# A change to a kernel

A Trainium2 kernel in Tile. Each change is traced through the code before it is run; then its result is given, and at the end why.

## The inputs

From the reference program:

~~~python
D_MODEL = 1024
BATCH = 1
SEQ = 1024
DEPTH = 1
N_HEADS = 8
N_KV_HEADS = 2
HEAD_DIM = 64
WINDOW = 128
BLOCK = 128
ATTN_Q = N_HEADS * HEAD_DIM
ATTN_KV = N_KV_HEADS * HEAD_DIM
N_BUCKETS = 32
MAX_EXACT = N_BUCKETS // 2
MAX_DISTANCE = 128
GM_WIDTH = 512
GM_GROUPS = 4
GM_GROUP_DIM = GM_WIDTH // GM_GROUPS
GM_CHUNK = 128
IN_WIDTH = ATTN_Q + 2 * ATTN_KV + 2 * GM_WIDTH + 2 * D_MODEL
N_GROUPS = 4
EXPERTS_PER_GROUP = 8
N_EXPERTS = N_GROUPS * EXPERTS_PER_GROUP
TOP_K = 2
D_EXPERT = 512
MOE_BLOCK = 128
EPS = 1e-6
NEG = -1e30
kernel_name = 'hybrid_swa_gmlp_hmoe_adaln'
_drawn_inputs = setup_inputs
def setup_inputs(seed: int = 0) -> dict:
    key = jax.random.key(seed)
    ks = jax.random.split(key, 26)
    def nrm(k, shape, scale):
        return jax.random.normal(k, shape, jnp.float32) * scale
    L = DEPTH
    return {
        'x': nrm(ks[0], (BATCH, SEQ, D_MODEL), 1.0),
        'c': nrm(ks[1], (BATCH, D_MODEL), 1.0),
        'positions': jnp.broadcast_to(jnp.arange(SEQ, dtype=jnp.int32), (BATCH, SEQ)),
        'rel_bias': nrm(ks[2], (N_BUCKETS, N_HEADS), 0.5),
        'w_ada': nrm(ks[3], (L, D_MODEL, 6 * D_MODEL), D_MODEL ** -0.5),
        'b_ada': nrm(ks[4], (L, 6 * D_MODEL), 0.02),
        'norm1_g': 1.0 + nrm(ks[5], (L, D_MODEL), 0.02),
        'w_in': nrm(ks[6], (L, D_MODEL, IN_WIDTH), D_MODEL ** -0.5),
        'sinks': nrm(ks[7], (L, N_HEADS), 0.5),
        'gm_ln_g': 1.0 + nrm(ks[8], (L, GM_WIDTH), 0.02),
        'gm_ln_b': nrm(ks[9], (L, GM_WIDTH), 0.02),
        'gm_w_s': nrm(ks[10], (L, GM_GROUPS, GM_CHUNK, GM_CHUNK), GM_CHUNK ** -0.5),
        'gm_b_s': 1.0 + nrm(ks[11], (L, GM_GROUPS, GM_CHUNK), 0.02),
        'p_a': nrm(ks[12], (L, ATTN_Q, D_MODEL), ATTN_Q ** -0.5),
        'p_b': nrm(ks[13], (L, GM_WIDTH, D_MODEL), GM_WIDTH ** -0.5),
        'w_o': nrm(ks[14], (L, D_MODEL, D_MODEL), D_MODEL ** -0.5),
        'norm2_g': 1.0 + nrm(ks[15], (L, D_MODEL), 0.02),
        'w_router_g': nrm(ks[16], (L, D_MODEL, N_GROUPS), D_MODEL ** -0.5),
        'b_router_g': nrm(ks[17], (L, N_GROUPS), 0.01),
        'w_router_e': nrm(ks[18], (L, D_MODEL, N_EXPERTS), D_MODEL ** -0.5),
        'b_router_e': nrm(ks[19], (L, N_EXPERTS), 0.01),
        'w_gate': nrm(ks[20], (L, N_EXPERTS, D_MODEL, D_EXPERT), D_MODEL ** -0.5),
        'w_up': nrm(ks[21], (L, N_EXPERTS, D_MODEL, D_EXPERT), D_MODEL ** -0.5),
        'w_down': nrm(ks[22], (L, N_EXPERTS, D_EXPERT, D_MODEL), D_EXPERT ** -0.5),
        'final_g': 1.0 + nrm(ks[23], (D_MODEL,), 0.02),
    }
def setup_inputs(seed=0):
    import zlib
    import numpy as np
    out = dict(_drawn_inputs(seed))
    spreads = {}
    factors = {'sinks': 37.422,
     'gm_ln_g': 54.196,
     'gm_ln_b': 47.918,
     'gm_b_s': 33.557,
     'b_router_g': 52.989,
     'b_router_e': 23.293,
     'final_g': 25.107,
     'rel_bias': 4.708,
     'norm2_g': 7.633}
    for name, (base, spread) in spreads.items():
        noise = np.random.default_rng([zlib.crc32(name.encode()), seed]).standard_normal(out[name].shape)
        drawn = base * np.exp(spread * noise) if base else spread * noise
        out[name] = jnp.asarray(drawn.astype(out[name].dtype))
    for name, factor in factors.items():
        out[name] = (out[name] * factor).astype(out[name].dtype)
    return out
~~~

## The kernel

This version passes the check below. Parts that the changes do not touch are left out, as marked.

~~~python
import math
from contextlib import ExitStack
import numpy as np
import concourse.bass as bass
import concourse.tile as tile
from concourse import mybir
from concourse.bass import ds
from concourse._compat import with_exitstack
F32 = mybir.dt.float32
F32R = mybir.dt.float32r
BF16 = mybir.dt.bfloat16
I32 = mybir.dt.int32
U32 = mybir.dt.uint32
AF = mybir.ActivationFunctionType
OP = mybir.AluOpType
AX = mybir.AxisListType
P = 128
D = 1024
T = 1024
HT = 512
NEG = -1e30
EPS = 1e-6
NE = 32
FE = 512
NO = 32
# ... lines 26 to 33 stand in the diff
    n = np.maximum(np.asarray(n), 0)
    nf = np.maximum(n, 1).astype(np.float32)
    large = 16 + (np.log(nf / np.float32(16)) / np.float32(math.log(8.0)) * np.float32(16)).astype(np.int32)
    return np.where(n < 16, n, np.minimum(large, 31))
BUCKETS = _bucket(np.arange(129))
THRESHOLDS = [int(np.argmax(BUCKETS >= i)) for i in range(1, 32)]
class Ring:
    def __init__(self, bufs):
        self.bufs, self.items, self.tiles, self.issued = bufs, [], {}, 0
# ... lines 43 to 52 left out
class Jobs:
# ... lines 54 to 58 left out
    def hook(self, i, fn):
        self.jobs[i][2].append(fn)
# ... lines 61 to 72 left out
def block_kernel(ctx: ExitStack, tc: tile.TileContext, x, c, positions, rel_bias, w_ada, b_ada,
# ... lines 74 to 79 left out
    PE, DVE, ACT, POOL, SP = nc.tensor, nc.vector, nc.scalar, nc.gpsimd, nc.sync
    def f(ap):
        return ap.bitcast(F32)
    keep = ctx.enter_context(tc.tile_pool(name="keep", bufs=1))
    big = ctx.enter_context(tc.tile_pool(name="big", bufs=7))
# ... lines 85 to 87 left out
    def nm(s):
        uid[0] += 1
        return f"{s}_{uid[0]}"
    def bigt(shape, dt=F32):
        return big.tile([P] + shape, dt, name=nm("big"), tag="big")
    def bank(shape=(512,)):
        return psum.tile([P] + list(shape), F32, name=nm("ps"), tag="ps")
# ... lines 95 to 97 left out
        PE.matmul(ps, lh, rh, start=start, stop=False)
        PE.matmul(ps, lh, rl, start=False, stop=False)
        PE.matmul(ps, ll, rh, start=False, stop=stop)
    biasd = dram.tile([9, P * 3072], F32, name="biasd")
    zd = dram.tile([2 * T, D], F32, name="zd")
    h2d = dram.tile([T, D], F32, name="h2d")
    jp = keep.tile([P, P], I32, name="jp")
    POOL.iota(jp, pattern=[[1, P]], base=0, channel_multiplier=-1)
    ident = keep.tile([P, P], F32, name="ident")
    DVE.tensor_scalar(ident, jp, 0.0, None, op0=OP.is_equal)
# ... lines 108 to 112 left out
    rc = keep.tile([P, 8, 2, 2], I32, name="rc")
    iota_c = keep.tile([P, 4], I32, name="iota_c")
# ... lines 115 to 127 left out
    NT = NE + len(more)
    tok_s = keep.tile([P, 4], I32, name="tok_s")
    ord_i = keep.tile([1, NE], I32, name="ord_i")
    ovf_i = keep.tile([1, NO], I32, name="ovf_i")
    tot_i = keep.tile([1, 1], I32, name="tot_i")
# ... lines 133 to 142 left out
    blk = keep.tile([P, 4, NT], F32, name="blk")
    prow_i = keep.tile([P, 2], I32, name="prow_i")
# ... lines 145 to 151 left out
    for g in range(4):
        for r in range(7):
            for b, n in enumerate(PLAN[g][r]):
                at = NE + more.index((g, r)) if b else 4 + 7 * g + r
                col = slice(at, at + 1)
# ... lines 157 to 161 left out
    def rsqrt(pool, v, n, scale):
        t = pool.tile([P, 3, n], F32, name=nm("rsq"), tag="rsq")
        y, a, h = t[:, 0], t[:, 1], t[:, 2]
        DVE.tensor_scalar(a, v, scale, EPS, op0=OP.mult, op1=OP.add)
        DVE.tensor_scalar(h, v, -0.5 * scale, -0.5 * EPS, op0=OP.mult, op1=OP.add)
        DVE.tensor_scalar(a.bitcast(I32), a.bitcast(I32), 1, None, op0=OP.arith_shift_right)
        DVE.tensor_scalar(y.bitcast(I32), a.bitcast(I32), -1.0, float(MAGIC), op0=OP.mult, op1=OP.add)
# ... lines 169 to 180 left out
    sm = p1.enter_context(tc.tile_pool(name="p1sm", bufs=2))
    tri_b = pc.tile([P, P], BF16, name="tri_b")
    DVE.tensor_scalar(tri_b, jp, 0.0, None, op0=OP.is_gt)
    ones_b = keep.tile([P, P], BF16, name="ones_b")
    DVE.memset(ones_b, 1.0)
    wide = sm.tile([P, 512], BF16, name="wide", tag="ht")
# ... lines 187 to 189 left out
    iota_i = keep.tile([P, P], I32, name="iota_i")
    POOL.iota(iota_i, pattern=[[1, P]], base=0, channel_multiplier=0)
    iota_u = pc.tile([P, NE], U32, name="iota_u")
    POOL.iota(iota_u, pattern=[[1, NE]], base=0, channel_multiplier=0)
    ebase = pc.tile([1, NE], BF16, name="ebase")
    DVE.tensor_scalar(ebase, iota_i[0:1, 0:NE], 1024.0, None, op0=OP.mult)
    raw_ada = {}
    def load_ada_q(i):
        t = bigt([8, 2, 256])
        for k0, k1 in ((0, 6), (6, 8)):
            for w, c0 in ((0, D), (1, 0)):
# ... lines 201 to 204 left out
    def load_x(h):
        t = bigt([4, D])
# ... lines 207 to 210 left out
    def acc_init(c0):
        a = sm.tile([P, 512], F32, name=nm("acc"), tag="acc", bufs=2)
# ... lines 213 to 238 left out
    pos2 = pc.tile([93, 2, 11], I32, name="pos2")
    rb = pc.tile([P, 32, 8], F32, name="rb")
    def first_loads():
        for a, b, row in ((0, 8, c), (8, 16, norm1_g), (16, 32, b_ada[:, 0:2 * D]), (32, 40, norm2_g),
                          (40, 44, gm_ln_g), (44, 48, gm_ln_b)):
            ACT.dma_start(c32[a:b], row.rearrange("o (k p) -> (o k) p", p=P))
# ... lines 245 to 265 left out
        DVE.tensor_scalar(cs, cs, 0.5, 0.5, op0=OP.mult, op1=OP.add)
# ... lines 267 to 284 left out
        DVE.tensor_scalar(tmp, src, 16, None, op0=OP.arith_shift_right)
        DVE.tensor_copy(hi, tmp)
        DVE.tensor_scalar(tmp, src, 65535, None, op0=OP.bitwise_and)
# ... lines 288 to 302 left out
    def bias_general():
        posflag = nc.values_load(flag_i[0:1, 0:1], min_val=0, max_val=1)
        with tc.If(posflag > 0):
# ... lines 306 to 314 left out
            with tc.For_i(0, 8, 1) as b:
                gA = bigt([16, 256])
                bt = gA[:, 0:8].rearrange("p a b -> p (a b)")
                kh, kl, dh, dl, wr, bk, tm = (gA[:, 8 + i] for i in range(7))
# ... lines 319 to 385 left out
        return DVE.tensor_tensor(lo, src, f(hi), op=OP.subtract)
    def split_piece(raw):
        hi = hl.tile([P] + list(raw.shape[1:]), F32R, name=nm("hi"), tag="hi")
# ... lines 389 to 391 left out
    R = {}
    hT, qT, KH, VV, UV, Y, M = {}, {}, {}, {}, {}, {}, {}
    def x_sq(h, i):
        if i == 0:
            R["ss", h] = sm.tile([P, 4], F32, name=nm("ss"), tag="ss")
        junk = xw.tile([P, D], F32, name=nm("junk"), tag="xw")
        ACT.activation(junk, xh[h][:, i], AF.Square, accum_out=R["ss", h][:, i:i + 1])
    def x_norm(h, i0, n):
        t = xh[h]
        ss = R["ss", h]
# ... lines 402 to 411 left out
        ps = bank()
# ... lines 413 to 416 left out
        ps = xps.pop((h, k))
        ht = sm.tile([P, HT], F32, name=nm("ht"), tag="ht")
        ACT.activation(ht, ps, AF.Identity, bias=sh1c[:, k:k + 1], scale=Gc[:, k:k + 1])
# ... lines 420 to 436 left out
    def ada_cols(i):
        raw, a = raw_ada.pop(i), R.pop(("acc", i))
        ps = bank((2, 2))
        s = slice(2 * i, 2 * i + 2)
        for w in range(2):
            for d in range(2):
                sl = slice(d * P, d * P + P)
# ... lines 444 to 513 left out
        ps = bank((4, P))
# ... lines 515 to 568 left out
        hi = sm.tile([P, 2, 512], F32R, name=nm("pth"), tag="ra", bufs=1)
# ... lines 570 to 577 left out
    def attn_pv(h, b, g):
        r = A_.pop(("pt", h, b, g))
        ps = bank()
# ... lines 581 to 584 left out
        oc = sm.tile([64, 512], F32, name=nm("oc"), tag="oc", bufs=1)
        ACT.copy(oc, ps[64:128])
        o = sm.tile([P, 2, P], F32, name=nm("o"), tag="o", bufs=2)
        pv = ps[0:64].rearrange("p (a e n) -> p e a n", a=2, e=2)
        ov = oc.rearrange("p (a e n) -> p e a n", a=2, e=2)
        DVE.tensor_tensor(o[0:64], pv[:, 0], ov[:, 0], op=OP.add)
        DVE.tensor_tensor(o[64:128], pv[:, 1], ov[:, 1], op=OP.add)
# ... lines 592 to 601 left out
    def gv_jobs(h, pi, ri):
        banks = []
        for kk in range(0, 8, 2):
# ... lines 605 to 607 left out
            def mm(kk=kk, slot=slot):
# ... lines 609 to 611 left out
                for tt in range(4):
                    for q in range(2):
                        k = kk + q
                        sl = slice(tt * P, tt * P + P)
                        mm3(banks[tt][:, 0:256], hT[h][0][:, k, sl], hT[h][1][:, k, sl], hi[:, q], lo[:, q],
# ... lines 617 to 623 left out
    def gm_ln(h):
        v = UV[h][1]
        mv = sm.tile([P, 4, 2], F32, name=nm("mv"), tag="mv")
        rs = sm.tile([P, 4], F32, name=nm("rs"), tag="rs")
        for tt in range(4):
            bst = sm.tile([P, 6], F32, name=nm("bst"), tag="bst")
# ... lines 630 to 632 left out
        rsqrt(sm, rs, 4, 1.0)
# ... lines 634 to 637 left out
        ps = bank((4, P))
# ... lines 639 to 642 left out
    def gm_sv(h, g):
        u, v = UV[h]
        bsr = R["bs"]
        ps = bank((4, P))
        for tt in range(4):
            PE.matmul(ps[:, tt], v[:, tt, g * P:g * P + P], wsT[:, g], start=True, stop=True)
        t = sm.tile([P, 4, P], F32, name=nm("ht"), tag="ht")
# ... lines 650 to 665 left out
    def pab_jobs(h, dp, ri):
# ... lines 667 to 688 left out
        def evb():
            for s in range(2):
# ... lines 691 to 693 left out
                for i, m in enumerate(M[h]):
# ... lines 695 to 706 left out
    cum = keep.tile([P, 2, NE], BF16, name="cum")
    X1 = {}
    def x1_part(t, n, ps):
        sl = slice(512 * n, 512 * n + 512)
        tm = sm.tile([P, 512], F32, name=nm("ht"), tag="ht")
        DVE.tensor_tensor(tm, ps, RW[0][:, sl], op=OP.mult)
        DVE.tensor_tensor(X1[t][:, sl], X1[t][:, sl], tm, op=OP.add)
        if n == 0:
            R["sq", t] = sm.tile([P, 2], F32, name=nm("sq"), tag="sq", bufs=4)
        ACT.activation(tm, X1[t][:, sl], AF.Square, accum_out=R["sq", t][:, n:n + 1])
    def r_setup():
        ps = bank()
# ... lines 719 to 721 left out
        DVE.tensor_tensor(wr, wr, g2c.unsqueeze(2).to_broadcast([P, 8, 40]), op=OP.mult)
# ... lines 723 to 725 left out
        ps = bank((4, P))
# ... lines 727 to 729 left out
    def r_pre(t, n):
        if n == 0:
            R["h", t] = xw.tile([P, D], F32, name=nm("h2"), tag="xw")
        sl = slice(512 * n, 512 * n + 512)
        POOL.tensor_tensor(R["h", t].rearrange("t (j p) -> t p j", j=8)[:, 64 * n:64 * n + 64],
                           X1[t][:, sl].rearrange("t (p j) -> t p j", j=8),
                           RW[2][:, sl].rearrange("t (p j) -> t p j", j=8), op=OP.mult)
    def r_sq(t):
        sq, ss = R.pop(("sq", t)), sm.tile([P, 1], F32, name=nm("rs"), tag="rs")
        DVE.tensor_tensor(ss, sq[:, 0:1], sq[:, 1:2], op=OP.add)
        rsqrt(sm, ss, 1, 1.0 / D)
        R["rs", t] = ss
    def r_logit(t):
        h2T = R.pop(("T", t))
        ps = bank()
        for k in range(8):
            PE.matmul(ps[:, 0:40], h2T[:, k], wr[:, k], start=(k == 0), stop=(k == 7))
        lg = sm.tile([P, 40], F32, name=nm("lg"), tag="lg")
        DVE.scalar_tensor_tensor(lg, ps[:, 0:40], R["rs", t], brt, op0=OP.mult, op1=OP.add)
        gm = sm.tile([P, 8], F32, name=nm("gm"), tag="gm")
        gi = sm.tile([P, 8], U32, name=nm("gi"), tag="gi")
        DVE.max(gm, lg[:, 0:8])
        DVE.max_index(gi, gm, lg[:, 0:8])
        pen = sm.tile([P, 4], F32, name=nm("pen"), tag="pen")
        DVE.tensor_tensor(pen, iota_u[:, 0:4], gi[:, 0:1].to_broadcast([P, 4]), op=OP.not_equal)
        le = sm.tile([P, 4, 8], F32, name=nm("le"), tag="le")
# ... lines 756 to 758 left out
        ei = sm.tile([P, 8], U32, name=nm("ei"), tag="ei")
        DVE.max(mx8[:, t], lef)
        DVE.max_index(ei, mx8[:, t], lef)
        oh = sm.tile([P, 2, NE], F32, name=nm("oh"), tag="oh")
        DVE.tensor_tensor(oh, iota_u.unsqueeze(1).to_broadcast([P, 2, NE]),
                          ei[:, 0:2].unsqueeze(2).to_broadcast([P, 2, NE]), op=OP.is_equal)
        Mb = sm.tile([P, NE], BF16, name=nm("Mb"), tag="Mb")
# ... lines 766 to 768 left out
    def r_rank(t):
        oh, Mb = R.pop(("oh", t))
        ps = bank()
        PE.matmul(ps[:, 0:NE], ones_b[0:1, :], ebase, start=True, stop=False)
        if t:
            PE.matmul(ps[:, 0:NE], ones_b, cum[:, t % 2], start=False, stop=False)
        PE.matmul(ps[:, 0:NE], tri_b, Mb, start=False, stop=True)
        sf = sm.tile([P, 2], F32, name=nm("sf"), tag="sf")
        jk = sm.tile([P, 2, NE], F32, name=nm("jk"), tag="jk")
        for k in range(2):
            DVE.scalar_tensor_tensor(jk[:, k], ps[:, 0:NE], 1.0, oh[:, k], op0=OP.mult, op1=OP.mult,
                                     accum_out=sf[:, k:k + 1])
        si = sm.tile([P, 2], I32, name=nm("si"), tag="si")
        DVE.tensor_copy(si, sf)
        DVE.tensor_scalar(rc[:, t, 0], si, 127, None, op0=OP.bitwise_and)
# ... lines 784 to 786 left out
        else:
            DVE.tensor_copy(cum[:, 1], Mb)
    def r_store(t):
        h2, x1, ss = R.pop(("h", t)), X1[t], R["rs", t]
        rows = slice(t * P, t * P + P)
        hv = h2.rearrange("t (j p) -> t j p", j=8)
        DVE.scalar_tensor_tensor(hv, hv, ss, RW[1].rearrange("t (p j) -> t j p", j=8), op0=OP.mult, op1=OP.add)
        R["h2d"] = POOL.dma_start(h2d[rows, :], h2)
        POOL.dma_start(zd[rows, :], x1)
    def ranks(eng, pool, t, iota):
        A = pool.tile([P, 2, P], F32, name=nm("tA"), tag="tA")
        eng.tensor_tensor(A, iota.unsqueeze(1).to_broadcast([P, 2, P]),
                          rc[:, t, 0].unsqueeze(2).to_broadcast([P, 2, P]), op=OP.is_equal)
        return A
    def one_hots(eng, pool, t, cols, n):
        A = ranks(eng, pool, t, iota_i)
        C = pool.tile([P, 2, n], F32, name=nm("tC"), tag="tC")
        eng.tensor_tensor(C, cols.unsqueeze(1).to_broadcast([P, 2, n]),
                          rc[:, t, 1].unsqueeze(2).to_broadcast([P, 2, n]), op=OP.is_equal)
        return A, C
    def to_ids(pool, ids, ps, n):
        tk = pool.tile([P, n], F32, name=nm("tk"), tag="tk")
        DVE.tensor_scalar(tk, ps, 0.0, float(4 * T + 1), op0=OP.is_equal, op1=OP.mult)
        return DVE.scalar_tensor_tensor(ids, ps, -1.0, tk, op0=OP.add, op1=OP.add)
    def tab_tok(t):
        if t == 0:
            R["tab"] = bank()
        ps = R["tab"][:, 0:4]
        A, C = one_hots(DVE, sm, t, iota_c, 4)
        DVE.tensor_tensor(C, C, tid1[:, t:t + 1].unsqueeze(1).to_broadcast([P, 2, 4]), op=OP.mult)
        for k in range(2):
            PE.matmul(ps, A[:, k], C[:, k], start=(t == 0 and k == 0), stop=(t == 7 and k == 1))
        if t == 7:
            R["ids"] = to_ids(sm, tok_s, ps, 4)
# ... lines 821 to 826 left out
    def gm_weights():
        ws = R["ws"]
        msk = sm.tile([P, P], F32, name="msk", tag="acc", bufs=2)
        DVE.tensor_scalar(msk, jp, 0.0, None, op0=OP.is_le)
        DVE.tensor_tensor(ws, ws, msk.unsqueeze(1).to_broadcast([P, 4, P]), op=OP.mult)
    def gm_trans():
        ws = R["ws"]
        ps = bank((4, P))
# ... lines 835 to 927 left out
    def later_chunk(c0):
# ... lines 929 to 939 left out
        def mm():
# ... lines 941 to 944 left out
            w, o = divmod(c0, D)
# ... lines 946 to 955 left out
            sl = slice(o, o + 512)
            row = sm.tile([1, 512], F32, name=nm("ht"), tag="ht")
            if w == 2:
                SP.dma_start(row, norm2_g[:, sl])
                DVE.scalar_tensor_tensor(row, ps[0:1], 1.0, row, op0=OP.add, op1=OP.mult)
            else:
                DVE.tensor_copy(row, ps[0:1])
            POOL.dma_start(rowd[w][:, sl], row)
        return [split_a, split_b, (split_c, mm)]
    def half(h):
# ... lines 966 to 968 left out
        first = len(jobs.jobs)
        ada = [2 * D + 512 * i for i in range(4)] if h == 0 else [5 * D, 5 * D + 512]
        for pi in range(2):
            j = gv_jobs(h, pi, ring.add(w_full(1280 + 256 * pi)))
            if pi == 0:
                jobs.hook(first, R["v"])
# ... lines 975 to 995 left out
        span = ja - first - 1
# ... lines 997 to 1006 left out
        for x_, kind, u in sorted(ev, reverse=True):
            pos = first + 1 + int(x_ * span / (n + 1.6))
            jobs.jobs[pos][2].insert(0, lambda kind=kind, u=u: step(kind, u))
    def wo_stream(h):
        def xl():
            t = bigt([4, D])
# ... lines 1013 to 1069 left out
        for d, fn in ((0, both(r_pre)), (0, r_sq), (0, both(r_tr)), (1, r_store), (2, r_logit), (4, r_rank)):
# ... lines 1071 to 1078 left out
    def wo_pass(n, tiles, skew=0):
        banks, slots, js = {}, [{} for _ in range(8)], []
# ... lines 1081 to 1109 left out
        jobs.hook(js[j], lambda i=i: (r_pre(i, 0), r_tr(i, 0)))
    for i, at in ((4, (1, 2, 4, 5, 7)), (5, (2, 3, 5, 6, 8))):
        for j, fn in zip(at, (lambda t: r_tr(t, 1), r_logit, r_rank, tab_tok, r_store)):
            jobs.hook(w2[j], lambda fn=fn, i=i: fn(i))
    for fn in (lambda t: r_tr(t, 1), r_store, r_logit, r_rank, tab_tok):
# ... lines 1115 to 1118 left out
    for i, j in enumerate((w0[0], w0[3], w0[6], w1[3], w2[0])):
        jobs.hook(j, lambda i=i: ring2.upto(i))
    ring2 = Ring(7)
    jobs2 = Jobs(2)
# ... lines 1123 to 1128 left out
    for i in range(7):
        for g in range(4):
            r = TURNS[g][i]
            blocks = [slot(g, r)] + [NE + j for j, x_ in enumerate(more) if x_ == (g, r)]
# ... lines 1133 to 1137 left out
    def expert_reg(c, eng):
        if (c, eng) not in regs:
            regs[c, eng] = eng.value_load(ord_i[0:1, c:c + 1], min_val=0, max_val=NE - 1)
# ... lines 1141 to 1145 left out
    def w2_load(c, w, down, parts=1, eng=SP):
        def load():
            t = bigt([4, D] if down else [8, FE])
            th = t.rearrange("p (h j) n -> p h (j n)", h=2 if down else 1)
            if late:
                src = parts_of(w[8 * c], down)
                for i in range(2):
                    if late["stage"] == 0 and i == 1:
                        gather(flat[0])
                    with tc.issue_after(R["gather" if late["stage"] or i else "h2d"].ins):
                        at = (slice(None), i) if down else (slice(None), 0, slice(i * 4 * HT, (i + 1) * 4 * HT))
                        POOL.dma_start(th[at], src[at])
# ... lines 1158 to 1163 left out
            if parts == 1:
                eng.dma_start(th, src)
            else:
                n = th.shape[2] * 2 // parts
# ... lines 1168 to 1173 left out
    def parts(i):
        return P // rows_of.get(i, P)
    def in_parts(ap, q):
        return ap if q == 1 else ap.rearrange("t (h n) -> (t h) n", h=q)
    def fetch(t, src, idx, q=1):
        return POOL.indirect_dma_start(out=t[:, 0:D // q], out_offset=None, in_=in_parts(src, q),
                                       in_offset=bass.IndirectOffsetOnAxis(ap=idx, axis=0),
                                       bounds_check=src.shape[0] * q - 1, oob_is_err=False)
    def put(dst, idx, t, q=1, **kw):
        return POOL.indirect_dma_start(out=in_parts(dst, q), out_offset=bass.IndirectOffsetOnAxis(ap=idx, axis=0),
                                       in_=t[:, 0:D // q], in_offset=None, bounds_check=dst.shape[0] * q - 1,
                                       oob_is_err=False, **kw)
    def gather(i, idx=None):
        t = wk.tile([P, D], F32, name=nm("xg"), tag="xg")
        R["gather"] = fetch(t, h2d, IDX[i][0] if idx is None else idx, parts(i))
        XG[i] = t
    Z, writes, reads = {}, [], []
    def z_get(i):
        z = wk.tile([P, D], F32, name=nm("z"), tag="z")
        g_ = fetch(z, zd, IDX[i][1], parts(i))
        for j, other in writes:
            if group[j] != group[i] or any(i in u and j in u for u in units):
                tc.declare_no_dep(g_.ins, other.ins, reason="a token's two experts are of one group")
        reads.append(g_)
        Z[i] = z
    def z_put(i, z):
        p_ = put(zd, IDX[i][2], z, parts(i))
        for j, other in writes:
            tc.declare_no_dep(p_.ins, other.ins, reason="a token has one first expert")
        for other in reads:
            tc.declare_no_dep(p_.ins, other.ins, reason="the second expert reads after the first has written")
        writes.append((i, p_))
    outs = []
    def o_put(i, y):
        p_ = put(out, IDX[i][3], y, parts(i))
        for other in outs:
            tc.declare_no_dep(p_.ins, other.ins, reason="a token has one second expert")
        outs.append(p_)
    def x_t(i):
        xg = XG.pop(i)
        q = parts(i)
        xg = xg[:, 0:D // q].rearrange("t (j p) -> t j p", j=8 // q)
# ... lines 1216 to 1224 left out
        hi = wk.tile([P, 8, P], F32R, name=nm("xTh"), tag="xTh")
# ... lines 1226 to 1233 left out
        hi = h2p.tile([P] + list(raw.shape[1:]), F32R, name=nm("hi"), tag="hi")
# ... lines 1235 to 1237 left out
    def gu_jobs(cs_, key, ri):
        js = []
        whole = any(rows_of[c] == P for c in cs_)
        for kk in range(0, 8, 2):
# ... lines 1242 to 1245 left out
            def mm(kk=kk, slot=slot):
                raw = ring2.get(ri)
                for c in cs_:
# ... lines 1249 to 1259 left out
            js.append(jobs2.add(split if whole else None, mm))
        return js
    def side(c, ps, xt, i, w, inner, start, stop):
        n, q = rows_of[c], parts(c)
# ... lines 1264 to 1269 left out
    def d_mm(cs_, kk, raw, hi=None, lo=None):
        for c in cs_:
# ... lines 1272 to 1280 left out
            for n in range(2):
                sl = slice(512 * n, 512 * n + 512)
                mm3(PS[c, "d"][n], ah[:, kk], al[:, kk], hi[:, sl], lo[:, sl], kk == 0, kk == 3)
    def d_jobs(cs_, ri):
        whole = any(rows_of[c] == P for c in cs_)
        for kk in range(4):
# ... lines 1287 to 1289 left out
            def mm(kk=kk, slot=slot):
                d_mm(cs_, kk, ring2.get(ri), *slot.get("p", ()))
            j = jobs2.add(split if whole else None, mm)
        return j
    def silu(i):
        n = FE // parts(i)
        s = wk.tile([P, FE], F32, name=nm("sl"), tag="sl")[:, 0:n]
# ... lines 1297 to 1301 left out
    def a_t(i):
        s = R.pop(("s", i))
        q = parts(i)
# ... lines 1305 to 1314 left out
        ps = bank((4, P))
        for k in range(4):
            PE.transpose(ps[:, k], s[:, k // 2, k % 2], ident)
        hi = wk.tile([P, 4, P], F32R, name=nm("aTh"), tag="aTh")
# ... lines 1319 to 1321 left out
    def y_part(i, w):
        q = parts(i)
        y = (bigt([D]) if i == "x" else wk.tile([P, D], F32, name=nm("y"), tag="y", bufs=YB))[:, 0:D // q]
        ps = PS.pop((i, "d"))
        for n, b in enumerate(ps if q == 1 else [ps]):
# ... lines 1327 to 1329 left out
                    DVE.scalar_tensor_tensor(y[pt], b[pt], w[pt], G2[1][pt, HT * e:HT * e + HT], op0=OP.mult, op1=OP.mult)
                continue
            sl = slice(HT * n, min(HT * n + HT, D // q))
            DVE.scalar_tensor_tensor(y[:, sl], b[:, 0:sl.stop - sl.start], w, G2[q][:, sl], op0=OP.mult, op1=OP.mult)
        return y
    def y_out(i):
        q = parts(i)
# ... lines 1337 to 1348 stand in the diff
            DVE.tensor_copy(ss, ps[:, 0:1])
        rsqrt(wk, ss, 1, 1.0 / D)
        if q == 2:
            for e in range(2):
                pt = slice(64 * e, 64 * e + 64)
                DVE.scalar_tensor_tensor(y[pt], z[pt], ss[pt], FG[1][pt, HT * e:HT * e + HT], op0=OP.mult, op1=OP.mult)
            return
        DVE.scalar_tensor_tensor(y, z, ss, FG[q], op0=OP.mult, op1=OP.mult)
    def each(fn, cs_):
        for c in cs_:
            fn(c)
    def ahead(i):
        def fn():
# ... lines 1362 to 1365 left out
        return fn
    i = 0
    for u, cs_ in enumerate(units):
        jg = gu_jobs(cs_, "g", ring2.add(w2_load(cs_[0], w_gate, False)))
        jobs2.hook(jg[-1], lambda cs_=cs_: each(silu, cs_))
        jd = jg[-1]
        if u:
            pv = units[u - 1]
            jobs2.hook(jg[0], lambda pv=pv: each(a_t, pv))
            jd = d_jobs(pv, ring2.add(w2_load(pv[0], w_down, True)))
# ... lines 1376 to 1382 stand in the diff
            jobs2.hook(ju[-2], ahead(i + 1))
        i += len(cs_)
        if u + 1 < NE and len(units[u + 1]) == 2:
# ... lines 1386 to 1392 stand in the diff
    h2p = p2.enter_context(tc.tile_pool(name="p2hl", bufs=HB, reuse_waits="tile"))
    wk = p2.enter_context(tc.tile_pool(name="p2wk", bufs=2, reuse_waits="tile"))
    G2 = {q: wk.tile([P, D // q], F32, name=f"g2_{q}", bufs=1) for q in (1, 4)}
    FG = {q: wk.tile([P, D // q], F32, name=f"fg_{q}", bufs=1) for q in (1, 4)}
    fold = wk.tile([P, 2, P], F32, name="fold", bufs=1)
    for j, n in ((0, 64), (1, 32)):
        DVE.tensor_scalar(fold[:, j].bitcast(I32), jp, n - 1, None, op0=OP.bitwise_and)
        DVE.tensor_scalar(fold[:, j], fold[:, j].bitcast(I32), 0.0, None, op0=OP.is_equal)
    rows_i = wk.tile([P, 4, NT], I32, name="rows_i", bufs=1)
    w_sb = wk.tile([P, NT], F32, name="w_sb", bufs=1)
    for c in flat:
        IDX[c] = [rows_i[:, k, c:c + 1] for k in range(4)]
        if c < 4:
            IDX[c][0] = IDX[c][1] = tok_s[:, c:c + 1]
        WGT[c] = w_sb[:, c:c + 1]
    for tag in ("xg", "z"):
        for i in range(2):
            t = wk.tile([P, D], F32, name=nm(tag), tag=tag)
            ACT.copy(t, zcol.to_broadcast([P, D]))
# ... lines 1412 to 1422 left out
        DVE.tensor_reduce(pg, lgs, axis=AX.X, op=OP.add)
        DVE.tensor_scalar(den, e21, 1.0, None, op0=OP.add)
        DVE.tensor_tensor(den, den, pg, op=OP.mult)
        DVE.reciprocal(wts[:, :, 0], den)
        DVE.tensor_tensor(wts[:, :, 1], wts[:, :, 0], e21, op=OP.mult)
    cols = wk.tile([P, NT], I32, name="cols", bufs=1)
    def row(n):
        return wk.tile([P, 4, n], F32, name=nm("ol"), bufs=1)
    def fl(ap):
        return ap.rearrange("p a b c -> p (a b c)" if len(ap.shape) == 4 else "p a b -> p (a b)")
    key, cap = row(8), row(8)
    def order_list():
        pc_ = bank()
        PE.matmul(pc_[:, 0:NE], ones_b, cum[:, 0], start=True, stop=True)
        E, S, top, rank, sel, at, r8 = row(8), row(8), row(1), row(1), row(4), row(8), row(8)
        b3 = wk.tile([P, FE], F32, name=nm("sl"), tag="sl")[:, 0:256].rearrange("p (a b c) -> p a b c", a=4, b=8)
        b4 = wk.tile([P, FE], F32, name=nm("sl"), tag="sl")[:, 0:128].rearrange("p (a b c) -> p a b c", a=4, b=8)
        DVE.scalar_tensor_tensor(fl(key), pc_[:, 0:NE], 32.0, fl(tie), op0=OP.mult, op1=OP.add)
        DVE.tensor_reduce(top, key, axis=AX.X, op=OP.max)
        DVE.tensor_tensor(b3, key.unsqueeze(2).to_broadcast([P, 4, 8, 8]), key.unsqueeze(3).to_broadcast([P, 4, 8, 8]),
                          op=OP.is_gt)
        DVE.tensor_reduce(r8, b3, axis=AX.X, op=OP.add)
        DVE.tensor_tensor(sel, fl(top).unsqueeze(1).to_broadcast([P, 4, 4]), top.to_broadcast([P, 4, 4]), op=OP.is_gt)
        DVE.tensor_reduce(rank, sel, axis=AX.X, op=OP.add)
        DVE.tensor_tensor(sel, gid.unsqueeze(2).to_broadcast([P, 4, 4]),
                          fl(rank).unsqueeze(1).to_broadcast([P, 4, 4]), op=OP.is_equal)
        DVE.tensor_tensor(b3, place.unsqueeze(1).unsqueeze(3).to_broadcast([P, 4, 8, 8]),
                          r8.unsqueeze(2).to_broadcast([P, 4, 8, 8]), op=OP.is_equal)
        DVE.tensor_tensor(b3, b3, eid.unsqueeze(2).to_broadcast([P, 4, 8, 8]), op=OP.mult)
        DVE.tensor_reduce(S, b3, axis=AX.X, op=OP.add)
        DVE.tensor_tensor(b4, sel.unsqueeze(2).to_broadcast([P, 4, 8, 4]),
                          S.rearrange("p g l -> p l g").unsqueeze(1).to_broadcast([P, 4, 8, 4]), op=OP.mult)
        DVE.tensor_reduce(E, b4, axis=AX.X, op=OP.add)
        oi = ord_i[:, 4:NE].rearrange("p (g r) -> p g r", g=4)
        DVE.tensor_copy(oi, E[0:1, :, 0:7])
        DVE.tensor_scalar(cols[:, 4:NE].rearrange("p (g r) -> p g r", g=4), E[:, :, 0:7], 8.0, None, op0=OP.mult)
        DVE.tensor_copy(cols[:, 0:4], iota_c)
        for j, (g, r) in enumerate(more):
            DVE.tensor_scalar(cols[:, NE + j:NE + j + 1], E[:, g, r:r + 1], 8.0, 1.0, op0=OP.mult, op1=OP.add)
        DVE.tensor_tensor(b4, rank.unsqueeze(3).to_broadcast([P, 4, 8, 4]),
                          gid.unsqueeze(1).unsqueeze(1).to_broadcast([P, 4, 8, 4]), op=OP.is_equal)
        DVE.tensor_tensor(b4, b4, room.rearrange("p g r -> p r g").unsqueeze(1).to_broadcast([P, 4, 8, 4]), op=OP.mult)
        DVE.tensor_reduce(at, b4, axis=AX.X, op=OP.add)
        DVE.tensor_tensor(b3, place.unsqueeze(1).unsqueeze(1).to_broadcast([P, 4, 8, 8]),
                          r8.unsqueeze(3).to_broadcast([P, 4, 8, 8]), op=OP.is_equal)
        DVE.tensor_tensor(b3, b3, at.unsqueeze(2).to_broadcast([P, 4, 8, 8]), op=OP.mult)
        DVE.tensor_reduce(cap, b3, axis=AX.X, op=OP.add)
    done_f = row(8)
    def left():
        pc_ = bank()
        PE.matmul(pc_[:, 0:NE], ones_b, cum[:, 0], start=True, stop=True)
        nbi = wk.tile([P, NE], I32, name="nbi", bufs=1)
# ... lines 1475 to 1477 left out
        DVE.tensor_scalar(nbi, nbi, 7, None, op0=OP.arith_shift_right)
        DVE.tensor_copy(fl(done_f), nbi)
        DVE.tensor_scalar(nbi, pc_[:, 0:NE], 127.0, None, op0=OP.add)
        DVE.tensor_scalar(nbi, nbi, 7, None, op0=OP.arith_shift_right)
        DVE.tensor_copy(nb, nbi)
        DVE.tensor_tensor(nb, nb, fl(done_f), op=OP.subtract)
        DVE.tensor_tensor(fl(cap), pc_[:, 0:NE], fl(cap), op=OP.is_gt)
        DVE.tensor_tensor(nb, nb, fl(cap), op=OP.mult)
        DVE.tensor_reduce(tot, nb[0:1], axis=AX.X, op=OP.add)
        DVE.tensor_copy(tot_i, tot)
    inm = wk.tile([P, 8, 2], F32, name="inm", bufs=1)
    pay = wk.tile([P, 8, 2], F32, name="pay", bufs=1)
    def visits():
        e_, w_ = (wk.tile([P, D], F32, name=nm("z"), tag="z")[:, 0:16 * NT].rearrange("p (t k c) -> p t k c", t=8, k=2)
                  for _ in range(2))
        pos = wk.tile([P, 8, 2], F32, name="pos", bufs=1)
        def const(k):
            return blk[:, k].unsqueeze(1).unsqueeze(1).to_broadcast([P, 8, 2, NT])
        DVE.tensor_tensor(e_, rc[:, :, 1].unsqueeze(3).to_broadcast([P, 8, 2, NT]),
                          cols.unsqueeze(1).unsqueeze(1).to_broadcast([P, 8, 2, NT]), op=OP.is_equal)
        DVE.tensor_tensor(w_, e_, const(0), op=OP.mult)
        DVE.tensor_reduce(pos, w_, axis=AX.X, op=OP.add)
        DVE.tensor_tensor(w_, e_, const(1), op=OP.mult)
        DVE.tensor_reduce(inm, w_, axis=AX.X, op=OP.add)
# ... lines 1502 to 1510 left out
    def table(t, cols, n):
        if t == 0:
            R["rest"] = bank()
        ps = R["rest"][:, 0:2 * n]
        A, C = one_hots(DVE, wk, t, cols, n)
# ... lines 1516 to 1518 left out
        for k in range(2):
            PE.matmul(ps, A[:, k], V[:, k].rearrange("p a b -> p (a b)"), start=(t == 0 and k == 0),
                      stop=(t == 7 and k == 1))
        return ps.rearrange("p (a n) -> p a n", a=2)
    def decode(v, n):
        tok = wk.tile([P, n], F32, name=nm("tk"), tag="tk")
        DVE.tensor_scalar(tok, v, 0.0, float(4 * T), op0=OP.is_equal, op1=OP.mult)
        DVE.scalar_tensor_tensor(tok, v, -1.0, tok, op0=OP.add, op1=OP.add)
        DVE.tensor_scalar(v, v, 1.5 * T, None, op0=OP.is_gt)
        DVE.scalar_tensor_tensor(tok, v, -2.0 * T, tok, op0=OP.mult, op1=OP.add)
        return tok
    def rows_table():
        ps, tv = R["rest"][:, 0:2 * NT].rearrange("p (a n) -> p a n", a=2), wk.tile([P, 2, NT], F32, name="tv", bufs=1)
        first, tm = wk.tile([P, 2, NT], F32, name="first", bufs=1), wk.tile([P, NT], F32, name="tm", bufs=1)
        DVE.tensor_copy(tv, ps)
        for j, n in ((0, 64), (1, 32)):
            pf = bank()[:, 0:2 * NT].rearrange("p (a n) -> p a n", a=2)
            DVE.tensor_scalar(first, tv, R["low"][:, j:j + 1], None, op0=OP.mult)
            PE.matmul(pf, fold[:, j], first, start=True, stop=True)
            for c in flat:
                if rows_of[c] == n:
                    R.setdefault(("seg", n), []).append(c)
            seg = sorted(R["seg", n])
            while seg:
                e = 1
                while e < len(seg) and seg[e] == seg[0] + e:
                    e += 1
                sl = slice(seg[0], seg[0] + e)
                DVE.tensor_copy(tv[:, :, sl], pf[:, :, sl])
                seg = seg[e:]
        DVE.tensor_copy(w_sb, tv[:, 0])
        sec, q, part = tv[:, 1], blk[:, 2], blk[:, 3]
        tok = decode(sec, NT)
        DVE.tensor_tensor(tok, tok, q, op=OP.mult)
        DVE.tensor_tensor(tok, tok, part, op=OP.add)
        DVE.tensor_copy(rows_i[:, 0], tok)
        DVE.tensor_tensor(sec, sec, q, op=OP.mult)
        DVE.scalar_tensor_tensor(rows_i[:, 1], sec, float(T), tok, op0=OP.mult, op1=OP.add)
        DVE.scalar_tensor_tensor(tm, q, float(T), tok, op0=OP.mult, op1=OP.add)
        DVE.scalar_tensor_tensor(rows_i[:, 2], sec, float(4 * T), tm, op0=OP.mult, op1=OP.add)
        DVE.tensor_tensor(sec, q, sec, op=OP.subtract)
# ... lines 1560 to 1562 left out
    def spread(dst):
        for n in range(2):
            sl, ps = slice(512 * n, 512 * n + 512), bank()
            PE.matmul(ps, ones[0:1, :], dst[1][0:1, sl], start=True, stop=True)
            ACT.copy(dst[1][:, sl], ps)
        for q in (4,):
            n = P // q
            for e in range(q):
                POOL.tensor_copy(dst[q][n * e:n * e + n], dst[1][n * e:n * e + n, D // q * e:D // q * e + D // q])
# ... lines 1572 to 1578 left out
    jobs2.hook(2, lambda: spread(G2))
    jobs2.hook(3, combine_weights)
    jobs2.hook(4, visits)
    jobs2.hook(5, lambda: spread(FG))
    for t in range(8):
        jobs2.hook(7 + t, lambda t=t: table(t, cols, NT))
    jobs2.hook(14, rows_table)
    jobs2.hook(100, left)
    jobs2.run()
    nover = nc.values_load(tot_i[0:1, 0:1], min_val=0, max_val=NO - 1)
    with tc.If(nover > 0):
        cums, other = wk.tile([P, NE], F32, name="cums", bufs=1), wk.tile([P, NE], F32, name="other", bufs=1)
        DVE.tensor_copy(cums, fl(key))
        for d in (1, 2, 4, 8, 16):
            DVE.tensor_copy(other[:, 0:d], cums[:, 0:d])
            DVE.tensor_tensor(other[:, d:], cums[:, d:], cums[:, 0:NE - d], op=OP.add)
            cums, other = other, cums
        oe = wk.tile([P, 4], F32, name="oe", bufs=1)
        DVE.tensor_scalar(other, cums, prow, None, op0=OP.is_le)
        DVE.tensor_reduce(oe[:, 0:1], other, axis=AX.X, op=OP.add)
        DVE.tensor_tensor(other, other, cums, op=OP.mult)
        DVE.tensor_reduce(oe[:, 1:2], other, axis=AX.X, op=OP.max)
        DVE.scalar_tensor_tensor(oe[:, 2:3], oe[:, 0:1], 8.0, prow, op0=OP.mult, op1=OP.add)
        DVE.tensor_tensor(oe[:, 2:3], oe[:, 2:3], oe[:, 1:2], op=OP.subtract)
        DVE.scalar_tensor_tensor(other, fl(eid), oe[:, 0:1], fl(done_f), op0=OP.is_equal, op1=OP.mult,
                                 accum_out=oe[:, 3:4])
        DVE.tensor_tensor(oe[:, 2:3], oe[:, 2:3], oe[:, 3:4], op=OP.add)
        DVE.tensor_scalar(oe[:, 0:1], oe[:, 0:1], float(NE - 1), None, op0=OP.min)
# ... lines 1607 to 1612 left out
        ov_i = wk.tile([P, 2, NO], I32, name="ov_i", bufs=1)
# ... lines 1614 to 1617 left out
        DVE.tensor_tensor(pay, pay, off, op=OP.mult)
        DVE.tensor_tensor(wts, wts, off, op=OP.mult)
# ... lines 1620 to 1627 left out
        with tc.For_i(0, nover, 1) as s:
            er = SP.value_load(ovf_i[0:1, ds(s, 1)], min_val=0, max_val=NE - 1)
            ia = wk.tile([P, 2], I32, name="ia", bufs=1)
# ... lines 1631 to 1635 left out
            for w, down in ((w_gate, False), (w_up, False), (w_down, True)):
                t = bigt([4, D] if down else [8, FE])
# ... lines 1638 to 1655 left out
            for kk in range(4):
                wh, wl = split2(raws[2][:, kk])
                for n in range(2):
                    sl = slice(512 * n, 512 * n + 512)
                    mm3(PS[X, "d"][n], ah[:, kk], al[:, kk], wh[:, sl], wl[:, sl], kk == 0, kk == 3)
            put(zd, ia[:, 1:2], y_part(X, wa), compute_op=OP.add)
        fin = wk.tile([P, 3, 8], F32, name="fin", bufs=1)
        fin_i = wk.tile([P, 2, 8], I32, name="fin_i", bufs=1)
        DVE.tensor_tensor(fin[:, 1], inm[:, :, 0], inm[:, :, 1], op=OP.mult)
        DVE.tensor_tensor(fin[:, 0], inm[:, :, 0], inm[:, :, 1], op=OP.max)
        DVE.tensor_scalar(fin[:, 2], tid1, -1.0, None, op0=OP.add)
        DVE.scalar_tensor_tensor(fin_i[:, 0], fin[:, 0], float(T), fin[:, 2], op0=OP.mult, op1=OP.add)
        DVE.scalar_tensor_tensor(fin_i[:, 1], fin[:, 1], float(4 * T), fin[:, 2], op0=OP.mult, op1=OP.add)
# ... lines 1669 to 1675 stand in the diff
        'gm_w_s', 'gm_b_s', 'p_a', 'p_b', 'w_o', 'norm2_g', 'w_router_g', 'b_router_g', 'w_router_e',
        'b_router_e', 'w_gate', 'w_up', 'w_down', 'final_g']
_OUTS = [((1, T, D), 'float32')]
def build(inputs):
    import concourse.bacc as _bacc
    nc = _bacc.Bacc("TRN2", target_bir_lowering=False, num_devices=1)
# ... lines 1682 to 1686 left out
    for i, (shape, dtype) in enumerate(_OUTS):
# ... lines 1688 to 1697 left out
~~~

## The check

Each version is built for the chip and then run in the instruction-level simulator with its race detector on. The run must end, and the outputs must be finite and agree with the reference within bounds. A version can fail by a data race, a semaphore race, a deadlock, NaN or inf, wrong values, a read of memory that it has not written, or a refusal by the build. The simulator fills memory that was never written with NaN and refuses most reads of bytes that still belong to an earlier tile. Tile gives a tile its slot at its first write; tiles of one tag take their slots in the order in which the code first writes them, while other ready work may be reordered; a deadlock over slots is found when the kernel is built.

## Change 1, to the kernel above

~~~diff
--- before.py
+++ after.py
@@ -26,8 +26,8 @@
 YB, HB = 1, 3
 PLAN = (((128, 128), (128,), (128,), (128,), (128,), (64,), (64,)),
         ((128, 64), (128,), (128,), (64,), (64,), (32,), (32,)),
-        ((128,), (128,), (64,), (64,), (32,), (32,), (32,)),
-        ((128,), (128,), (64,), (64,), (64,), (64,), (32,)))
+        ((128,), (128,), (64,), (64,), (64,), (64,), (32,)),
+        ((128,), (128,), (64,), (64,), (32,), (32,), (32,)))
 TURNS = ((5, 1, 0, 2, 6, 3, 4), (1, 3, 4, 0, 5, 2, 6), (2, 0, 3, 4, 1, 5, 6), (0, 2, 3, 4, 1, 5, 6))
 MAGIC = 0x5F3759DF
 def _bucket(n):
@@ -1337,12 +1337,21 @@
         y, z = y_part(i, WGT[i]), Z.pop(i)[:, 0:D // q]
         (POOL if q == 1 else DVE).tensor_tensor(z, z, y, op=OP.add)
         z_put(i, z)
+        R["yz", i] = y, z
+    def y_sq(i):
         if i >= 4:
-            norm(z, y, q)
-            o_put(i, y)
-    def norm(z, y, q):
+            R["ss", i] = n_sq(*R["yz", i])
+    def y_norm(i):
+        if i >= 4:
+            n_out(*R["yz", i], R["ss", i], parts(i))
+    def y_put(i):
+        if i >= 4:
+            o_put(i, R["yz", i][0])
+    def n_sq(y, z):
         ss = wk.tile([P, 1], F32, name=nm("ss"), tag="ss")
         ACT.activation(y, z, AF.Square, accum_out=ss)
+        return ss
+    def n_out(y, z, ss, q):
         if q > 1:
             ps = bank()
             PE.matmul(ps[:, 0:1], fold[:, q // 4], ss, start=True, stop=True)
@@ -1376,7 +1385,12 @@
             jobs2.hook(jd, lambda pv=pv: each(y_out, pv))
         ju = gu_jobs(cs_, "u", ring2.add(w2_load(cs_[0], w_up, False)))
         jobs2.hook(ju[-1], lambda cs_=cs_: each(mul, cs_))
-        jobs2.hook(ju[1], lambda cs_=cs_: each(z_get, cs_))
+        jobs2.hook(jg[2], lambda c=cs_[0]: z_get(c))
+        if len(cs_) == 2:
+            jobs2.hook(ju[1], lambda c=cs_[1]: z_get(c))
+        if u:
+            for k, fn in enumerate((y_sq, y_norm, y_put)):
+                jobs2.hook(ju[k], lambda fn=fn, pv=pv: each(fn, pv))
         if len(cs_) == 1:
             jobs2.hook(jd, ahead(i))
         else:
@@ -1386,7 +1400,8 @@
             jobs2.hook(ju[-2], ahead(i))
     jobs2.hook(ju[-1], lambda cs_=cs_: each(a_t, cs_))
     jd = d_jobs(cs_, ring2.add(w2_load(cs_[0], w_down, True, 4)))
-    jobs2.hook(jd, lambda cs_=cs_: each(y_out, cs_))
+    for fn in (y_out, y_sq, y_norm, y_put):
+        jobs2.hook(jd, lambda fn=fn, cs_=cs_: each(fn, cs_))
     jobs.run()
     p1.close()
     p2 = ExitStack()
@@ -1669,7 +1684,7 @@
         for t in range(8):
             z, y = bigt([D]), bigt([D])
             fetch(z, zd, fin_i[:, 0, t:t + 1])
-            norm(z, y, 1)
+            n_out(y, z, n_sq(y, z), 1)
             put(out, fin_i[:, 1, t:t + 1], y)
     p2.close()
 _INS = ['x', 'c', 'positions', 'rel_bias', 'w_ada', 'b_ada', 'norm1_g', 'w_in', 'sinks', 'gm_ln_g', 'gm_ln_b',
~~~

### Trace

1. Hunks in order.
- PLAN: rows 2 and 3 are swapped. This alters `rows_of`, `room`, `blk` and which visits are 64 or 32 rows.
- y_out: the norm and `o_put` leave `y_out` and become `y_sq`, `y_norm` and `y_put`. `R["yz", i]` carries tiles of tags "y" (bufs `YB` = 1) and "z" (bufs 2). `n_sq` and `n_out` touch "ss" and, for q > 1, one PSUM bank.
- Unit loop: `z_get` for a unit's first block moves from `ju[1]` to `jg[2]`, and a second block stays at `ju[1]`. The three new parts for `pv` hang on `ju[0]`, `ju[1]` and `ju[2]`.
- Tail: the four functions run in turn on the last `jd`.
- Overflow path: `n_out(y, z, n_sq(y, z), 1)`.

2. PLAN. Old row 2 has `(64, 64, 32, 32, 32)` after its two 128s, and row 3 has `(64, 64, 64, 64, 32)`. The swap keeps seven ranks per group and the same multiset of sizes. `more` comes from groups 0 and 1 only, with `(128, 128)` and `(128, 64)`, so NT is unchanged. The segment runs in `rows_table` are built from `rows_of`, so they follow the plan. A group that no longer fits its room goes through `left` to the overflow loop. No fault is visible here.

3. Names and operands of the split norm. `n_sq(*R["yz", i])` receives (y, z) in the order of its parameters. `n_out(*R["yz", i], R["ss", i], parts(i))` gives (y, z, ss, q), which matches. In `n_out` the old body continues with the same names. The overflow call has y and z in the right order. The operands are those the old `norm` used on the same engines, in the same memories.

4. Job numbers. `gu_jobs` adds one job for each kk in `range(0, 8, 2)`, so four; `d_jobs` adds four and returns the last. Unit 0: g is jobs 0 to 3 and u is 4 to 7. Unit 1: g is 8 to 11, d(0) is 12 to 15 and u is 16 to 19. This takes `jobs2.add` as returning the list index; its body is left out, but `first = len(jobs.jobs)` and the hooks on 2, 3, 4 and `7 + t` use the same numbering.

5. The moved `z_get` on the first trip. Before the change, unit 0 had it on `ju[1]`, job 5. Now `jobs2.hook(jg[2], lambda c=cs_[0]: z_get(c))` puts it on job 2. Its inputs: `IDX[0][1]` is `tok_s[:, 0:1]`, written in phase 1, and `zd` rows come from `r_store`. The data is present.

6. Who else uses tag "z" near job 2? `visits`, on `jobs2.hook(4, visits)`, takes two tiles: `e_, w_ = (wk.tile([P, D], F32, name=nm("z"), tag="z")... for _ in range(2))`. Before them come two initial tiles, filled by `ACT.copy(t, zcol.to_broadcast([P, D]))`.
- Old order of first writes: init A, init B, `e_`, `w_` (job 4), z(0) (job 5), z(1) (job 17). When z(0) wants a slot, it waits for `e_`, which dies inside `visits`.
- New order: init A, init B, z(0) (job 2), `e_`, `w_` (job 4), z(1) (job 10).
With two slots, z(0) takes A's slot and `e_` takes B's. `w_` must then wait until z(0) is released, or `e_`. `e_` is an input of `DVE.tensor_tensor(w_, e_, const(0), op=OP.mult)`, the first write of `w_`, so `e_` cannot be released before it. Only z(0) can give the slot.

7. When is z(0) released? Its last accessors are in `y_out(0)`: `tensor_tensor(z, z, y, op=OP.add)` and `z_put(i, z)`. For i < 4 the new parts do nothing. `y_out(0)` is hooked on `jd` of unit 1, job 15. Its `y_part(0)` reads `PS.pop((i, "d"))`, the banks of the d(0) products, jobs 12 to 15. So `w_` waits for the down projection of unit 0.

8. Can d(0) be reached without `w_`? Program order alone would not stop it, since other ready work may be reordered; a real dependence or a slot order is needed. `visits` produces `pos` and `inm` from `w_`. The `table` hooks on jobs 7 to 14 form V, whose lines are left out, and multiply it into `R["rest"] = bank()`, taken at t = 0 on job 7. The value consumed by `rows_table` is the weight and first/second marks, and the `pay`/`inm` buffers are filled from `visits`. So the first write of the "rest" bank sits behind `w_`.

`bank()` always uses `tag="ps"`. Tiles of one tag are first written in the order in which the code writes them. "rest" is first written at job 7; the d(0) banks are first written at job 12 (kk = 0, `start` true), later. The d(0) banks may not be first written before "rest".

9. The loop closes: `w_` needs the release of z(0); that needs `z_put(0)`; that needs the d(0) banks; those come after "rest" in the ps order; "rest" needs V; V needs `visits`; `visits` needs `w_`. None of these edges depends on the data or on timing. Could V avoid `w_`? The left-out lines 1502 to 1510 and 1516 to 1518 are not seen, but `rows_table` carries `sec = tv[:, 1]`, the second-visit mark, and in the printed part the visiting position is computed only through `w_` into `pos`. So that escape looks closed.

10. Two further places, briefly. For unit 4, the `z_get` of its block is now on jg[2] while `z_put(3)` comes at the later `jd`, and `z_put` calls `declare_no_dep` against every earlier read. A token whose first expert is visit 3 and whose second is visit 4 would then read its row in the second half of `zd` before it is written. From unit 5 on, `pv` is of another group, since the loop cycles g = 0 to 3. Whether unit 4 meets this depends on the ranked groups of the data, so it is only possible.

For pairs, `each(y_out, pv)` writes y of the second block while y of the first, in the single slot, is still needed by `y_sq`, `y_norm` and `y_put` later. The second y waits for the first's `o_put`. For q == 1 the first block's norm needs no bank, so scheduling it earlier would resolve this; both pairs lead with a 128-row block. That need not block by itself, though z and PSUM slots tighten around it.

11. Weighing. The cycle through tag "z" at job 4 stands on every schedule and is met at build, before any value could be read too early. The stale read at unit 4 and the pair over `YB` = 1 rank below it. The forecast is that the scheduler finds no slot for `w_` and the build reports a deadlock.

Verdict before the run: it deadlocks (chance of passing: 7 in 100).

### Result

The version deadlocked.

~~~text
DeadlockException: Deadlock detected!
Tile z_1203_7579 (needed by I-7582, InstTensorTensor from kernel.py::1513) is waiting for a slot of tag 'z' of pool 'p2wk' (bufs=2); all of that tag's slots are held by z_1188_7510, z_1202_7578.
Tile tA_1228_7684 (needed by I-7685, InstTensorTensor from kernel.py::798) is waiting for a slot of tag 'tA' of pool 'p2wk' (bufs=2); all of that tag's slots are held by tA_1214_7636, tA_1223_7665.
Tile tC_1229_7686 (needed by I-7687, InstTensorTensor from kernel.py::804) is waiting for a slot of tag 'tC' of pool 'p2wk' (bufs=2); all of that tag's slots are held by tC_1215_7638, tC_1224_7667.
Tile hi_1226_7674 (needed by I-7676, InstTensorCopy from kernel.py::385) is waiting for a slot of tag 'hi' of pool 'p2hl' (bufs=3); all of that tag's slots are held by hi_1209_7614, hi_1211_7624, hi_1217_7645.
Tile big_1231_7693 (needed by I-7694, InstDMACopy from kernel.py::1165) is waiting for a slot of tag 'big' of pool 'big' (bufs=7); all of that tag's slots are held by big_1017_6831, big_1045_6931, big_1064_7019, big_1155_7394, big_1156_7396, big_1185_7498, big_1208_7612.
If the tiles on a line above must be live at the same time, raise bufs= for their tag or give some of them another tag.
  line 1710, in kernel: nc, arrays = build(inputs)
  line 1705, in build: with tile.TileContext(nc) as tc:
~~~

## Trying a fix

Steps 6 to 9 found it: z_1203_7579 is `w_`, z_1188_7510 is z(0) and z_1202_7578 is `e_`, under bufs=2; the other lines queue behind. The `jg[2]` hook is the fault at unit 0. Step 10's early read at unit 4 gets the same cure.

~~~diff
--- before.py
+++ after.py
@@ -1386,5 +1386,5 @@
         ju = gu_jobs(cs_, "u", ring2.add(w2_load(cs_[0], w_up, False)))
         jobs2.hook(ju[-1], lambda cs_=cs_: each(mul, cs_))
-        jobs2.hook(jg[2], lambda c=cs_[0]: z_get(c))
+        jobs2.hook(ju[1] if u in (0, 4) else jg[2], lambda c=cs_[0]: z_get(c))
         if len(cs_) == 2:
             jobs2.hook(ju[1], lambda c=cs_[1]: z_get(c))
~~~

With z(0) on job 5, `e_` and `w_` die inside `visits` and give their slots to z(0) and z(1). Unit 4's read stands after `z_put(3)` in the code, as before the change; later neighbours are of different groups. The risk left is at the pairs, where the second y waits for the first's `o_put` under `YB` = 1; the 128-row first block needs no norm bank, so no cycle shows. Dependences that rest on left-out lines could still surprise. Chance of passing: 76 in 100.

The patched version passed the check.

The run confirms that the check passes with both fetches on `ju[1]`; it does not test the unit 4 half of the condition alone, and the patched version was not run on a chip. The patch cures the fault for the check. It gives up the early first-block fetch in units 0 and 4 and keeps it elsewhere. That unit 4's early read was a fault rests on left-out lines and the data.

## Why change 1 failed

The stated check gives the rule: slots go by first write, in code order within a tag. Holders that are released only through work behind the waiting tile close a cycle when they hold all of that tag's slots. The link through tag "ps" and the left-out lines of `table` is likely; no "ps" line is printed.

Before the change, unit 0's fetch on `ju[1]` came after `visits`, so both scratch tiles had their slots first.

On a chip. The build stops while the instructions are being ordered, so no program exists and nothing reaches a chip.

The trace in hindsight. Steps 6 and 7 decided it, and both hold: they predicted the two holders and the waiter.

Step 8's link from `visits` to V, and step 9's "that escape looks closed", rest on left-out lines; the stall and the pass agree with them without printing them. Step 4 assumed that job indices follow call order.

The runs do not settle step 10's early read at unit 4. In the patched version unit 4's fetch is again on `ju[1]`, in the code after the `jd` that holds unit 3's `z_put`, but no run tested it alone. The pairs still share one y slot with `YB` = 1, and the pass shows that this wait does not deadlock.

To carry over. When a tile's first write is moved earlier among jobs, list every other user of its tag in code order with the slot count, scratch users included, and check that at least one holder can be released without the tile that waits.
